# A change to a kernel

A Trainium2 kernel in Tile for eight cores. Each change is traced through the code before it is run; then its result is given, and at the end why.

## The inputs

From the reference program:

~~~python
D_MODEL = 1024
BATCH = 1
SEQ = 1024
DEPTH = 1
CHUNK = 64
HEAD_DIM = 64
SB_HEADS = 8
SB_WIDTH = SB_HEADS * HEAD_DIM
SW_Q_HEADS = 8
SW_KV_HEADS = 2
SW_GROUP = SW_Q_HEADS // SW_KV_HEADS
SW_WIDTH = SW_Q_HEADS * HEAD_DIM
SW_KV_WIDTH = SW_KV_HEADS * HEAD_DIM
WINDOW = 128
WINDOW_CHUNKS = WINDOW // CHUNK
Q_BLOCK = 128
N_BRANCH = 2
IN_WIDTH = 3 * SB_WIDTH + SW_WIDTH + 2 * SW_KV_WIDTH + N_BRANCH * D_MODEL
IN_SPLITS = (SB_WIDTH, 2 * SB_WIDTH, 3 * SB_WIDTH,
             3 * SB_WIDTH + SW_WIDTH,
             3 * SB_WIDTH + SW_WIDTH + SW_KV_WIDTH,
             3 * SB_WIDTH + SW_WIDTH + 2 * SW_KV_WIDTH,
             3 * SB_WIDTH + SW_WIDTH + 2 * SW_KV_WIDTH + D_MODEL)
PEER_HEADS = 8
PEER_NKEYS = 128
PEER_EXPERTS = PEER_NKEYS * PEER_NKEYS
PEER_QDIM = 256
PEER_HALF = PEER_QDIM // 2
PEER_TOPK = 16
PEER_BLOCK = 128
RMS_EPS = 1e-6
kernel_name = 'hybrid_sb_swa_peer_adaln_block'
_drawn_inputs = setup_float32
def setup_float32(seed: int = 0) -> dict:
    key = jax.random.key(0)
    ks = jax.random.split(key, 16)
    f32 = jnp.float32
    d = D_MODEL
    return {
        'x': jax.random.normal(ks[0], (BATCH, SEQ, d), f32),
        'c': jax.random.normal(ks[1], (BATCH, d), f32),
        'w_ada': jax.random.normal(ks[2], (DEPTH, d, 6 * d), f32) * d ** -0.5,
        'b_ada': jax.random.normal(ks[3], (DEPTH, 6 * d), f32) * 0.01,
        'norm1_g': 1.0 + 0.02 * jax.random.normal(ks[4], (DEPTH, d), f32),
        'w_in': jax.random.normal(ks[5], (DEPTH, d, IN_WIDTH), f32) * d ** -0.5,
        'sb_proj': jax.random.normal(ks[6], (DEPTH, SB_WIDTH, d), f32) * SB_WIDTH ** -0.5,
        'sw_proj': jax.random.normal(ks[7], (DEPTH, SW_WIDTH, d), f32) * SW_WIDTH ** -0.5,
        'sw_sinks': jax.random.normal(ks[8], (DEPTH, SW_Q_HEADS), f32),
        'w_out': jax.random.normal(ks[9], (DEPTH, d, d), f32) * d ** -0.5,
        'norm2_g': 1.0 + 0.02 * jax.random.normal(ks[10], (DEPTH, d), f32),
        'peer_wq': jax.random.normal(ks[11], (DEPTH, d, PEER_HEADS * PEER_QDIM), f32) * d ** -0.5,
        'peer_sub_keys': jax.random.normal(ks[12], (DEPTH, PEER_HEADS, 2, PEER_NKEYS, PEER_HALF), f32) * PEER_HALF ** -0.5,
        'peer_u': jax.random.normal(ks[13], (DEPTH, PEER_EXPERTS, d), f32) * d ** -0.5,
        'peer_v': jax.random.normal(ks[14], (DEPTH, PEER_EXPERTS, d), f32) * PEER_HEADS ** -0.5,
        'final_g': 1.0 + 0.02 * jax.random.normal(ks[15], (d,), f32),
    }
def setup_float32(seed=0):
    import zlib
    import numpy as np
    out = dict(_drawn_inputs(seed))
    spreads = {}
    factors = {'b_ada': 3.125,
     'norm1_g': 3.929,
     'sw_sinks': 187.392,
     'norm2_g': 10.487,
     'final_g': 22.541}
    for name, (base, spread) in spreads.items():
        noise = np.random.default_rng([zlib.crc32(name.encode()), seed]).standard_normal(out[name].shape)
        drawn = base * np.exp(spread * noise) if base else spread * noise
        out[name] = jnp.asarray(drawn.astype(out[name].dtype))
    for name, factor in factors.items():
        out[name] = (out[name] * factor).astype(out[name].dtype)
    return out
def setup_inputs():
    return {k: jnp.asarray(v).astype(jnp.bfloat16) for k, v in setup_float32(0).items()}
~~~

## The kernel

This version passes the check below.

~~~python
from concourse import mybir
import concourse.bass as bass
BF = mybir.dt.bfloat16
H = mybir.dt.float16
F = mybir.dt.float32
FR = mybir.dt.float32r
I32 = mybir.dt.int32
A = mybir.ActivationFunctionType
O = mybir.AluOpType
X = mybir.AxisListType.X
GROUPS = [list(range(8))]
NEG = -1.0e6
KB = 1024
CORES = ("core_a", "core_b", "hbm")
def input_shard_spec():
    return {
        "w_ada": (None, None, CORES),
        "b_ada": (None, CORES),
        "peer_u": (None, CORES, None),
        "peer_v": (None, CORES, None),
        "sw_sinks": (None, CORES),
    }
def kernel(tc, ins, outs):
    with tc.sbuf_pool(name="sb", bufs=1) as P, tc.psum_pool(name="ps", bufs=1) as PS:
        body(tc, ins, outs, P, PS)
def body(tc, ins, outs, P, PS, dbg=None, stop=None):
    nc = tc.nc
    v, s, g, pe = nc.vector, nc.scalar, nc.gpsimd, nc.tensor
    uid = [0]
    def T(shape, dt, kb, name):
        uid[0] += 1
        return P.tile(shape, dt, name=f"{name}_{uid[0]}", tag=f"{name}_{uid[0]}", offset=int(kb * KB))
    def PA(name, dt=F):
        return PS.tile([128, 1024], dt, name=name, tag="A", bufs=2)
    def PB(name, dt=F):
        return PS.tile([128, 512 if dt == F else 1024], dt, name=name, tag="B", bufs=2)
    def P1(name, tag, dt=F):
        return PS.tile([128, 512 if dt == F else 1024], dt, name=name, tag=tag, bufs=1)
    def exchange(out, in_, **kw):
        with tc.collective(replica_groups=GROUPS, shared_outs=[out], sems=1) as cc:
            (r,) = cc.sems
            inc = cc.remote_dma_broadcast_einops(out, in_, remote_sem=r, **kw)
            cc.wait_inc(r, inc, acquire=[out])
    ident = T([128, 128], BF, 168, "ident")
    identh = T([128, 128], H, 168.25, "identh")
    identf = T([128, 128], F, 168.5, "identf")
    sbmask = T([128, 128], BF, 169, "sbmask")
    swbias = T([128, 256], BF, 169.25, "swbias")
    iota_b = T([128, 128], BF, 169.75, "iota_b")
    modT = T([128, 8, 6], F, 170, "modT")
    smallv = T([128, 128], F, 170.25, "smallv")
    fg_b = T([128, 1024], BF, 170.75, "fg_b")
    g1_b = T([128, 1024], F, 172.75, "g1_b")
    E8 = T([8, 8, 128], FR, 176.75, "E8")
    x1 = T([128, 1024], F, 184.75, "x1")
    xown = T([128, 1024], BF, 188.75, "xown")
    nidx = T([128, 128], I32, 190.75, "nidx")
    payl = T([128, 50], I32, 191.25, "payl")
    gvec = T([128, 2, 8], F, 191.5, "gvec")
    pid = nc.sync.partition_id()
    kvh = pid // 4
    cvec = T([128, 8], BF, 166, "cvec")
    bada = T([1, 768], BF, 0, "bada")
    gb16 = T([8, 2, 128], BF, 1.5, "gb16")
    sink1 = T([128, 1], BF, 167.75, "sink1")
    wada = T([128, 8, 768], BF, 96, "wada")
    wb = T([128, 8, 640], BF, 128, "wb")
    nc.sync.dma_start(out=cvec[:], in_=ins["c"][0].rearrange("(p k) -> p k", k=8))
    nc.sync.dma_start(out=bada[:], in_=ins["b_ada"][:, :])
    wv = ins["w_ada"][0].rearrange("(p k) n -> p k n", k=8)
    for q in range(2):
        nc.sync.dma_start(out=wada[:, 4 * q:4 * q + 4, :], in_=wv[:, 4 * q:4 * q + 4, :])
    nc.sync.dma_start(out=gb16[:, 0, :], in_=ins["norm1_g"][0].rearrange("(k p) -> k p", p=128))
    nc.sync.dma_start(out=gb16[:, 1, :], in_=ins["norm2_g"][0].rearrange("(k p) -> k p", p=128))
    nc.sync.dma_start(out=sink1[:], in_=ins["sw_sinks"][0:1, 0:1].to_broadcast([128, 1]))
    wi = ins["w_in"][0].rearrange("(k p) n -> p k n", p=128)
    for hf in range(2):
        nc.sync.dma_start(out=xown[hf * 64:hf * 64 + 64, :], in_=ins["x"][0, bass.ds(pid * 64 + hf * 512, 64), :])
    cols = ((0, 64, pid * 64 + 1536), (64, 64, pid * 64), (128, 64, kvh * 64 + 2048), (192, 64, pid * 64 + 512),
            (256, 64, pid * 64 + 1024), (320, 64, kvh * 64 + 2176), (384, 128, pid * 128 + 2304), (512, 128, pid * 128 + 3328))
    for c0, n, src in cols[:4]:
        nc.sync.dma_start(out=wb[:, :, c0:c0 + n], in_=wi[:, :, bass.ds(src, n)])
    onesf = T([128, 128], F, 4, "onesf")
    zc = T([128, 128], F, 4.5, "zc")
    mf = T([128, 128], F, 5, "mf")
    iot = T([128, 128], F, 5.5, "iot")
    d0 = T([128, 256], F, 6, "d0")
    d1 = T([128, 256], F, 7, "d1")
    slopes = T([128, 8], F, 2.25, "slopes")
    slope = T([128, 1], F, 2.5, "slope")
    nhalf = smallv[:, 112:113]
    g.memset(nhalf, -0.5)
    g.memset(onesf[:], 1.0)
    g.affine_select(identf[:], onesf[:], pattern=[[-1, 128]], compare_op=O.is_equal, fill=0.0, base=0, channel_multiplier=1)
    v.tensor_copy(ident[:], identf[:])
    v.tensor_copy(identh[:], identf[:])
    g.memset(zc[:], 0.0)
    g.affine_select(mf[:], zc[:], pattern=[[-1, 128]], compare_op=O.is_gt, fill=NEG, base=0, channel_multiplier=1)
    v.tensor_copy(sbmask[:], mf[:])
    g.iota(iot[:], pattern=[[1, 128]], base=0, channel_multiplier=0, allow_small_or_imprecise_dtypes=True)
    v.tensor_copy(iota_b[:], iot[:])
    v.tensor_copy(E8[:], identf[0:8, 0:8].unsqueeze(2).to_broadcast([8, 8, 128]))
    for h in range(8):
        g.memset(slopes[:, h:h + 1], -8.0 * 2.0 ** (-(h + 1)))
    nc.sync.dma_start(out=slope[:], in_=slopes[:, bass.ds(pid, 1)])
    g.iota(nidx[:], pattern=[[1, 128]], base=0, channel_multiplier=0)
    off = 0
    for a in range(8):
        n = 16 // (a + 1)
        g.iota(payl[:, off:off + n], pattern=[[1, n]], base=16 * a, channel_multiplier=0)
        off += n
    g.iota(payl[:, 42:50], pattern=[[16, 8]], base=128, channel_multiplier=0)
    with tc.high_priority(offset=-300):
        g.iota(d0[:], pattern=[[-1, 256]], base=128, channel_multiplier=1, allow_small_or_imprecise_dtypes=True)
        v.tensor_scalar(d1[:], d0[:], -1.0, None, op0=O.mult)
        v.tensor_tensor(d0[:], d0[:], d1[:], O.max)
        v.tensor_scalar(d0[:], d0[:], slope[:, 0:1], None, op0=O.mult)
        v.memset(d0[0:64, 0:64], NEG)
        v.memset(d0[0:64, 192:256], NEG)
        v.memset(d0[64:128, 0:128], NEG)
        v.tensor_copy(swbias[:], d0[:])
    csf = T([128, 8], F, 166.25, "csf")
    csh = T([128, 8], H, 166.5, "csh")
    one1 = T([1, 1], H, 166.75, "one1")
    mymod = T([128, 6], F, 167, "mymod")
    s.activation(csf[:], cvec[:], A.Silu)
    v.tensor_copy(csh[:], csf[:])
    v.memset(one1[:], 1.0)
    ps_m = PB("ps_m")
    for j in range(6):
        for k in range(8):
            pe.matmul(ps_m[:, j:j + 1], wada[:, k, j * 128:(j + 1) * 128], csh[:, k:k + 1], start=(k == 0), stop=False)
        pe.matmul(ps_m[:, j:j + 1], bada[0:1, j * 128:(j + 1) * 128], one1[:], start=False, stop=True)
    v.tensor_copy(mymod[:], ps_m[:, 0:6])
    exchange(modT[:], mymod[:], repeat="R p j -> S p R j")
    mod = modT[:].rearrange("p r j -> p (r j)")
    ps_g = PB("ps_g", BF)
    for i in range(2):
        pe.transpose(ps_g[:, i * 8:i * 8 + 8], gb16[0:8, i, :], ident[0:8, 0:8])
    v.tensor_copy(gvec[:].rearrange("p a k -> p (a k)"), ps_g[:, 0:16])
    a1, a2 = smallv[:, 32:40], smallv[:, 40:48]
    v.scalar_tensor_tensor(a1, mod[:, 8:16], 1.0, gvec[:, 0, :], O.add, O.mult)
    v.scalar_tensor_tensor(a2, mod[:, 32:40], 1.0, gvec[:, 1, :], O.add, O.mult)
    ssc = smallv[:, 0:2]
    xn1 = T([128, 1024], H, 8, "xn1")
    hown = [T([128, 4, 128], H, 80 + n, "hown") for n in range(2)]
    hT = [T([128, 8, 4, 128], H, 112 + 8 * n, "hT") for n in range(2)]
    s.activation(xn1[:], xown[:], A.Square, scale=1.0 / 32.0, accum_out=ssc[:, 0:1])
    v.tensor_scalar(ssc[:, 1:2], ssc[:, 0:1], 1e-6, None, op0=O.add)
    g.tensor_tensor(ssc[:, 1:2], ssc[:, 1:2], nhalf, O.pow)
    v.tensor_scalar(xn1[:], xown[:], ssc[:, 1:2], None, op0=O.mult)
    pxs = [P1("pxa", "C", H), P1("pxb", "D", H)]
    for n in range(2):
        for k in range(4):
            b = n * 4 + k
            pe.transpose(pxs[k % 2][:, b * 128:(b + 1) * 128], xn1[:, b * 128:(b + 1) * 128], identh[:])
    for n in range(2):
        for k in range(4):
            b = n * 4 + k
            src = pxs[k % 2][:, b * 128:(b + 1) * 128]
            if k % 2 == 0:
                v.tensor_scalar(hown[n][:, k, :], src, a1[:, b:b + 1], mod[:, b:b + 1], op0=O.mult, op1=O.add)
            else:
                s.activation(hown[n][:, k, :], src, A.Identity, bias=mod[:, b:b + 1], scale=a1[:, b:b + 1])
    with tc.collective(replica_groups=GROUPS, shared_outs=[hT[0][:], hT[1][:]], sems=2) as cc:
        incs = [cc.remote_dma_broadcast_einops(hT[n][:], hown[n][:], remote_sem=cc.sems[n], repeat="R p k t -> S p R k t") for n in range(2)]
        for n in range(2):
            cc.wait_inc(cc.sems[n], incs[n], acquire=[hT[n][:]])
    E = mybir.EngineType
    ordered = dict(engines={E.PE, E.DVE, E.Activation, E.Pool})
    with tc.manual_schedule(engines={E.SP}):
        v.tensor_copy(wb[0:1, 0, 256:257], hown[1][0:1, 0, 0:1])
        for c0, n, src in cols[4:]:
            nc.sync.dma_start(out=wb[:, :, c0:c0 + n], in_=wi[:, :, bass.ds(src, n)])
        urs = []
        uv = ins["peer_u"][0].rearrange("(a p) d -> p a d", p=128)
        def uload(q):
            ur = T([128, 4, 1024], BF, (64, 72)[q % 2], "ur")
            if q < 2:
                g.tensor_copy(ur[0:1, 0, 0:1], hT[1][0:1, 0, 0, 0:1])
            nc.sync.dma_start(out=ur[:], in_=uv[:, 4 * q:4 * q + 4, :])
            urs.append(ur)
        uload(0)
        projs = [T([128, 4, 1024], BF, 138, "projs"), T([128, 4, 1024], BF, 176.75, "projs")]
        wo = T([128, 8, 1024], BF, 96, "wo")
        g.tensor_copy(projs[0][0:1, 0, 0:1], hT[1][0:1, 0, 0, 0:1])
        g.tensor_copy(wo[0:1, 0, 0:1], hT[1][0:1, 0, 0, 0:1])
        uload(1)
        for i, n in enumerate(("sb_proj", "sw_proj")):
            nc.sync.dma_start(out=projs[i][:], in_=ins[n][0].rearrange("(q p) n -> p q n", p=128))
        nc.sync.dma_start(out=wo[:], in_=ins["w_out"][0].rearrange("(k p) n -> p k n", p=128))
        nc.sync.dma_start(out=fg_b[:], in_=ins["final_g"][:].unsqueeze(0).to_broadcast([128, 1024]))
    row8 = T([8, 128], FR, 167.5, "row8")
    ps_t2 = PB("ps_t2")
    pe.transpose(ps_t2[0:8, 0:128], mod[:, 16:24], identf[:])
    v.tensor_copy(row8[:], ps_t2[0:8, 0:128])
    for n in range(2):
        ps_g1 = PB("ps_g1")
        for a in range(4):
            pe.matmul(ps_g1[:, a * 128:(a + 1) * 128], E8[:, 4 * n + a, :], row8[:], start=True, stop=True)
        s.mul(g1_b[:, n * 512:(n + 1) * 512], ps_g1[:], 0.5)
    qT = T([128, 1024], FR, 148, "qT")
    kT = [T([128, 1024], FR, 184.75, "kT"), T([128, 1024], FR, 152, "kT")]
    v.memset(kT[0][64:128, :].bitcast(F), 0.0)
    v.memset(kT[1][0:64, :].bitcast(F), 0.0)
    warm = smallv[:, 26:27]
    with tc.manual_schedule(**ordered):
        pps = {}
        for n in (0, 1):
            pp = PA("pp")
            for i in (1, 0):
                pps[i, n] = pp[:, i * 512:(i + 1) * 512]
        for m in range(2):
            for n in (0, 1):
                for i in (1, 0):
                    for k in range(4):
                        pe.matmul(pps[i, n].rearrange("p (a t) -> p a t", a=8), wb[:, 4 * m + k, i * 128:(i + 1) * 128],
                                  hT[m][:, :, k, 64 * n:64 * n + 64], start=(m == 0 and k == 0), stop=(m == 1 and k == 3))
        s.activation(warm, nhalf, A.Softplus)
        for n in (0, 1):
            ns = slice(n * 512, (n + 1) * 512)
            v.tensor_copy(kT[1][64:128, ns], pps[1, n][64:128])
            v.tensor_copy(kT[0][0:64, ns], pps[1, n][0:64])
            s.copy(qT[:, ns], pps[0, n])
    def zmm(j, tag="A"):
        z = PA("z") if tag == "A" else PB("z")
        W = 128 * (j + 1)
        for n in range((W + 511) // 512):
            c0, c1 = n * 512, min(W, n * 512 + 512)
            pe.matmul(z[:, c0:c1], qT[:, j * 128:(j + 1) * 128], kT[1][:, c0:c1], start=True, stop=True, skip_group_check=True)
            if c1 == W:
                pe.matmul(z[:, W - 128:W], ident[:], sbmask[:], start=False, stop=True, skip_group_check=True)
        return z, W
    sinkc = smallv[:, 48:49]
    v.tensor_copy(sinkc, sink1[:])
    mx, nm, den, es = smallv[:, 56:64], smallv[:, 64:72], smallv[:, 72:80], smallv[:, 80:88]
    pw = T([128, 8, 256], H, 0, "pw")
    pT = T([128, 8, 256], H, 4, "pT")
    vt = T([128, 8, 128], H, 156, "vt")
    gss = [T([128, 8, 2, 64], H, 158 + 2 * n, "gs") for n in range(2)]
    grs = [T([128, 8, 2, 64], H, 162 + 2 * n, "gr") for n in range(2)]
    UT = T([128, 16, 8, 128], BF, 32, "UT")
    Ls, zs, ats, scs = {}, {}, {}, {}
    def first(j):
        off = 8 * KB + 512 * sum(range(j + 2, 9))
        z, W = zmm(j)
        Ls[j] = T([128, W], F, off / KB, "L")
        s.activation(Ls[j][:], z[:, 0:W], A.Softplus, scale=0.125)
    def scan(j):
        L = Ls[j]
        v.tensor_tensor_scan(L[:, ::-1], L[:, ::-1], L[:, ::-1], 0.0, O.add, O.max)
    def second(j):
        zs[j] = zmm(j, "A" if j > 3 else "B")
    def wsub(j):
        z, W = zs[j]
        L = Ls[j]
        v.scalar_tensor_tensor(L[:], z[:, 0:W], 0.125, L[:], O.mult, O.subtract)
    def expw(j):
        ats[j] = T([128, 128 * (j + 1)], H, (28.25, 27.75, 27, 26, 26.25, 24.75, 23, 21)[j], "at")
        s.activation(ats[j][:], Ls[j][:], A.Exp)
    pvs = {}
    def values(hf, tag="D"):
        pv = P1("pv", tag)
        for m in range(2):
            for k in range(4):
                pe.matmul(pv[:].rearrange("p (a t) -> p a t", a=8), wb[:, 4 * m + k, 256:384], hT[m][:, :, k, 64 * hf:64 * hf + 64], start=(m == 0 and k == 0), stop=(m == 1 and k == 3))
        vT = T([128, 512], H, 95, "vT")
        s.copy(vT[:], pv[:])
        return vT
    def vturn(hf, vT, tag="D"):
        pv = P1("pv2", tag, H)
        for a in range(4):
            pe.transpose(pv[:, a * 128:(a + 1) * 128], vT[:, a * 128:(a + 1) * 128], identh[:])
        v.tensor_copy(vt[:, 4 * hf:4 * hf + 4, :].rearrange("p a d -> p (a d)"), pv[:, 0:512])
    def window(q):
        scw = P1("scw", "DC"[q % 2])
        sv = scw[:].rearrange("p (a n) -> p a n", n=256)
        scs[q] = sv
        for b in range(2):
            a = 2 * q + b
            qb = qT[:, a * 128:(a + 1) * 128]
            if a == 0:
                pe.matmul(sv[:, b, 0:128], qb, kT[0][:, 0:128], start=True, stop=True, skip_group_check=True)
                pe.matmul(sv[:, b, 128:256], qb, kT[0][:, 0:128], start=False, stop=True, skip_group_check=True)
            else:
                pe.matmul(sv[:, b, :], qb, kT[0][:, (a - 1) * 128:(a + 1) * 128], start=(b == 0), stop=True, skip_group_check=True)
            pe.matmul(sv[:, b, :], ident[:], swbias[:], start=False, stop=True, skip_group_check=True)
    def wmax(q):
        sv = scs[q]
        if q == 0:
            v.memset(sv[:, 0, 0:128], 8 * NEG)
        hs = slice(2 * q, 2 * q + 2)
        v.tensor_reduce(mx[:, hs], sv[:, :, :], X, O.max)
        v.tensor_scalar(mx[:, hs], mx[:, hs], 0.125, sinkc, op0=O.mult, op1=O.max)
        v.tensor_scalar(nm[:, hs], mx[:, hs], -1.0, None, op0=O.mult)
    def wexp(q):
        for b in range(2):
            a = 2 * q + b
            s.activation(pw[:, a, :], scs[q][:, b, :], A.Exp, bias=nm[:, a:a + 1], scale=0.125, accum_out=den[:, a:a + 1])
    def wnorm(hf):
        hs = slice(hf * 4, hf * 4 + 4)
        s.activation(es[:, hs], nm[:, hs], A.Exp, bias=sinkc, scale=1.0)
        v.tensor_tensor(den[:, hs], den[:, hs], es[:, hs], O.add)
        v.reciprocal(den[:, hs], den[:, hs])
        for a in range(hf * 4, hf * 4 + 4):
            (g if hf else v).tensor_scalar(pw[:, a, :], pw[:, a, :], den[:, a:a + 1], None, op0=O.mult)
    def wturn(hf):
        pt2 = PB("pt2", H)
        for b in range(8):
            pe.transpose(pt2[:, b * 128:(b + 1) * 128], pw[:, hf * 4 + b // 2, (b % 2) * 128:(b % 2 + 1) * 128], identh[:])
        v.tensor_copy(pT[:, hf * 4:hf * 4 + 4, :].rearrange("p a n -> p (a n)"), pt2[:])
    def turn(j):
        W = 128 * (j + 1)
        pt = PB("pt", H)
        for i in range(j + 1):
            pe.transpose(pt[:, i * 128:(i + 1) * 128], ats[j][:, i * 128:(i + 1) * 128], identh[:])
        atT = T([128, W], H, (30.75, 30.25, 29.5, 28.5, 9.5, 8, 29.5, 27.5)[j], "atT")
        (v.tensor_copy if j % 2 else s.copy)(atT[:, 0:W], pt[:, 0:W])
        return atT
    def outs_sb(j, atT, py):
        for i in range(j + 1):
            pe.matmul(py[0:64, (j % 4) * 128:(j % 4 + 1) * 128], vt[:, i, 0:64], atT[:, i * 128:(i + 1) * 128], start=(i == 0), stop=(i == j))
    def outs_sw(hf, py):
        for a in range(hf * 4, hf * 4 + 4):
            o = py[64:128, (a % 4) * 128:(a % 4 + 1) * 128]
            if a > 0:
                pe.matmul(o, vt[:, a - 1, 64:128], pT[:, a, 0:128], start=True, stop=False)
            pe.matmul(o, vt[:, a, 64:128], pT[:, a, 128:256], start=(a == 0), stop=True)
    def gates(i):
        n, j = i // 2, i % 2
        pv = PB("pvg")
        for m in range(2):
            for k in range(4):
                pe.matmul(pv[:].rearrange("p (a t) -> p a t", a=8), wb[:, 4 * m + k, 384 + 128 * j:512 + 128 * j],
                          hT[m][:, :, k, 64 * n:64 * n + 64], start=(m == 0 and k == 0), stop=(m == 1 and k == 3))
        return pv
    def gates2(i, pv):
        n, j = i // 2, i % 2
        s.activation(gss[n][:, :, j, :], pv[:].rearrange("p (a t) -> p a t", a=8), A.Tanh, scale=0.5)
    def uturn(i, tag="C"):
        pu = PB("pu", BF) if tag == "B" else P1("pu", tag, BF)
        for k in range(8):
            pe.transpose(pu[:, k * 128:(k + 1) * 128], urs[i // 4][:, i % 4, k * 128:(k + 1) * 128], ident[:])
        dst = UT[:, i, :, :].rearrange("p k e -> p (k e)")
        if i % 5 in (0, 2, 4):
            v.tensor_copy(dst, pu[:])
        else:
            s.copy(dst, pu[:])
    wqs = [T([128, 8, 1024], BF, 64, "wq"), T([128, 8, 1024], BF, 96, "wq")]
    wqv = ins["peer_wq"][0].rearrange("(k p) n -> p k n", p=128)
    h2h = T([128, 2, 8, 64], H, 146, "h2h")
    evs = [T([128, 8, 8, 64], H, 80, "every"), T([128, 8, 8, 64], H, 128, "every")]
    gS = [T([128, 16, 512], H, 112, "gS"), T([128, 16, 512], H, 80, "gS")]
    ss2 = smallv[:, 88:92]
    def ysend(hf, py):
        yT = T([128, 512], H, 95, "yT")
        s.copy(yT[:], py[:])
        ybuf = T([128, 8, 64], H, 166, "ybuf")
        exchange(ybuf[:], yT[:].rearrange("p (a t) -> p a t", t=64), rearrange="R p S t -> S p R t")
        return ybuf
    def merge(hf, ybuf):
        ys = T([128, 2, 4, 64], H, 167, "ys")
        for i in range(2):
            yv = ybuf[64 * i:64 * i + 64].rearrange("p (q b) t -> p b q t", b=2)
            v.tensor_copy(ys[0:64, i], yv[:, 0])
            v.tensor_copy(ys[64:128, i], yv[:, 1])
        psm = PA("psm")
        for i in range(2):
            for r in range(8):
                for q in range(4):
                    pe.matmul(psm[:, i * 512 + r * 64:i * 512 + r * 64 + 64], projs[i][:, q, r * 128:(r + 1) * 128], ys[:, i, q, :], start=(q == 0), stop=(q == 3))
        mm = [T([128, 8, 64], F, 88 + 2 * i, "mm") for i in range(2)]
        mT = T([128, 8, 64], H, 92, "mT")
        for i in range(2):
            v.scalar_tensor_tensor(mm[i][:], grs[hf][:, :, i, :], 1.0, psm[:, i * 512:(i + 1) * 512].rearrange("p (r t) -> p r t", r=8), O.add, O.mult)
        v.tensor_tensor(mT[:], mm[0][:], mm[1][:], O.add)
        return mT
    def project(hf, mT):
        hs = slice(hf * 64, hf * 64 + 64)
        xn2 = T([128, 1024], H, 93, "xn2")
        for n in range(2):
            cs = slice(n * 512, n * 512 + 512)
            po = PB("pso")
            for k in range(8):
                pe.matmul(po[hs, :], mT[:, k, :], wo[:, k, cs], start=(k == 0), stop=(k == 7))
            v.tensor_tensor(x1[hs, cs], po[hs, :], g1_b[hs, cs], O.mult)
            v.tensor_tensor(x1[hs, cs], x1[hs, cs], xown[hs, cs], O.add)
            s.activation(xn2[hs, cs], x1[hs, cs], A.Square, scale=1.0 / 32.0, accum_out=ss2[hs, n:n + 1])
        return xn2
    def norm2(hf, xn2):
        hs = slice(hf * 64, hf * 64 + 64)
        rs = ss2[hs, 3:4]
        v.tensor_scalar(rs, ss2[hs, 0:1], ss2[hs, 1:2], 1e-6, op0=O.add, op1=O.add)
        g.tensor_tensor(rs, rs, smallv[hs, 112:113], O.pow)
        v.tensor_scalar(xn2[hs, 0:512], x1[hs, 0:512], rs, None, op0=O.mult)
        s.activation(xn2[hs, 512:1024], x1[hs, 512:1024], A.Copy, scale=rs)
    def h2turn(hf, xn2, tags="CD"):
        hs = slice(hf * 64, hf * 64 + 64)
        phs = [P1("ph", tags[0], H), P1("ph", tags[1], H)] if tags != "BB" else [PB("ph", H), PB("ph", H)]
        for k in range(8):
            pe.transpose(phs[k % 2][:, k * 64:(k + 1) * 64], xn2[hs, k * 128:(k + 1) * 128], identh[hs, hs])
        for k in range(8):
            src = phs[k % 2][:, k * 64:(k + 1) * 64]
            if k % 2 == 0:
                v.tensor_scalar(h2h[:, hf, k, :], src, a2[:, k:k + 1], mod[:, 24 + k:25 + k], op0=O.mult, op1=O.add)
            else:
                s.activation(h2h[:, hf, k, :], src, A.Identity, bias=mod[:, 24 + k:25 + k], scale=a2[:, k:k + 1])
        exchange(evs[hf][:], h2h[:, hf], repeat="R p k t -> S p R k t")
    def speer(hf, e):
        pS = PA("pS")
        for b in range(2):
            o = pS[:, b * 512:(b + 1) * 512].rearrange("p (r t) -> p r t", r=8)
            for k in range(8):
                pe.matmul(o, UT[:, e + b, k, :], evs[hf][:, :, k, :], start=(k == 0), stop=(k == 7))
        s.activation(gS[hf][:, e:e + 2, :].rearrange("p e t -> p (e t)"), pS[:], A.Gelu)
    def wqload(q, dep):
        w = wqs[q // 2][:, :, (q % 2) * 512:(q % 2 + 1) * 512]
        g.tensor_copy(w[0:1, 0, 0:1], dep)
        nc.sync.dma_start(out=w, in_=wqv[:, :, q * 512:(q + 1) * 512])
    h = {}
    with tc.manual_schedule(engines={E.PE, E.DVE, E.Activation, E.Pool, E.SP}):
        first(3)
        first(2)
        scan(3)
        first(1)
        scan(2)
        first(0)
        scan(1)
        vT = values(0)
        scan(0)
        vturn(0, vT)
        window(1)
        first(7)
        second(3)
        wsub(3)
        wmax(1)
        first(6)
        second(2)
        wsub(2)
        window(0)
        first(5)
        second(1)
        wsub(1)
        wmax(0)
        first(4)
        second(0)
        wsub(0)
        expw(3)
        expw(2)
        g0 = gates(0)
        expw(1)
        expw(0)
        scan(7)
        wexp(1)
        wexp(0)
        h[3] = turn(3)
        gates2(0, g0)
        h[2] = turn(2)
        wnorm(0)
        g1 = gates(1)
        h[1] = turn(1)
        scan(6)
        h[0] = turn(0)
        py = P1("py", "D")
        outs_sb(3, h[3], py)
        outs_sb(2, h[2], py)
        wturn(0)
        gates2(1, g1)
        outs_sb(1, h[1], py)
        outs_sb(0, h[0], py)
        outs_sw(0, py)
        ybuf0 = ysend(0, py)
        exchange(grs[0][:], gss[0][:], rearrange="R p S j t -> S p R j t")
        window(3)
        scan(5)
        second(7)
        uturn(0, "B")
        wmax(3)
        scan(4)
        wsub(7)
        expw(7)
        vT = values(1)
        second(6)
        wexp(3)
        wsub(6)
        vturn(1, vT)
        expw(6)
        uturn(1)
        window(2)
        second(5)
        uturn(2)
        wsub(5)
        expw(5)
        wmax(2)
        wexp(2)
        h[7] = turn(7)
        second(4)
        wsub(4)
        expw(4)
        g2 = gates(2)
        wnorm(1)
        h[6] = turn(6)
        gates2(2, g2)
        g3 = gates(3)
        uturn(3)
        gates2(3, g3)
        mT = merge(0, ybuf0)
        for q in (2, 3):
            if q == 2:
                g.tensor_copy(urs[0][0:1, 0, 0:1], ybuf0[0:1, 0, 0:1])
            uload(q)
        h[5] = turn(5)
        xn2 = project(0, mT)
        uturn(4)
        h[4] = turn(4)
        norm2(0, xn2)
        uturn(5)
        wturn(1)
        h2turn(0, xn2, "BB")
        py = P1("py", "D")
        outs_sb(7, h[7], py)
        outs_sb(6, h[6], py)
        outs_sb(5, h[5], py)
        outs_sb(4, h[4], py)
        outs_sw(1, py)
        ybuf1 = ysend(1, py)
        exchange(grs[1][:], gss[1][:], rearrange="R p S j t -> S p R j t")
        for i in range(6, 16):
            uturn(i, "CBDB"[i % 4])
        for q in range(2):
            wqload(q, evs[0][0:1, 0, 0, 0:1])
        kraw = T([128, 16, 128], BF, 24, "kraw")
        nc.sync.dma_start(out=kraw[:], in_=ins["peer_sub_keys"][0].rearrange("h q n c -> n (h q) c"))
        for e in (0, 2):
            speer(0, e)
        mT = merge(1, ybuf1)
        speer(0, 4)
        xn2 = project(1, mT)
        for q in (2, 3):
            wqload(q, xn2[64:65, 0:1])
        speer(0, 6)
        norm2(1, xn2)
        speer(0, 8)
        h2turn(1, xn2)
        keyT = T([128, 16, 128], FR, 148, "keyT")
        for q in range(2):
            pk = P1("pk", "CD"[q], BF)
            for i in range(8):
                pe.transpose(pk[:, i * 128:(i + 1) * 128], kraw[:, q * 8 + i, :], ident[:])
            s.copy(keyT[:, q * 8:q * 8 + 8, :].rearrange("p a b -> p (a b)"), pk[:])
    for e in (10, 12, 14):
        speer(0, e)
    if stop == "x1":
        for n_, t_ in (("d_x1", x1), ("d_q", qT), ("d_k", kT), ("d_gr", gr), ("d_yb", ybuf)):
            dbg(n_, t_)
        return
    qf = T([128, 16, 128], FR, 4, "qf")
    sc = T([128, 16, 128], F, 12, "sc")
    sci = sc[:].bitcast(I32)
    sc2 = T([128, 16, 128], F, 20, "sc2")
    tv = T([128, 8, 2, 16], F, 28, "tv")
    tvf = tv[:].rearrange("p h q a -> p (h q) a")
    for q in range(4):
        pq = PB("pq")
        for i in range(4):
            hp = q * 4 + i
            for k in range(8):
                pe.matmul(pq[:, i * 128:(i + 1) * 128].rearrange("p (f t) -> p f t", f=2), wqs[hp // 8][:, k, (hp % 8) * 128:(hp % 8 + 1) * 128], h2h[:, :, k, :], start=(k == 0), stop=(k == 7))
        s.copy(qf[:, q * 4:q * 4 + 4, :].rearrange("p a b -> p (a b)"), pq[:])
        psc = P1("psc", "CD"[q % 2])
        for i in range(4):
            hp = q * 4 + i
            pe.matmul(psc[:, i * 128:(i + 1) * 128], qf[:, hp, :], keyT[:, hp, :], start=True, stop=True)
        v.scalar_tensor_tensor(
            sci[:, q * 4:q * 4 + 4, :], psc[:].bitcast(I32).rearrange("p (a b) -> p a b", a=4), -128,
            nidx[:].unsqueeze(1).to_broadcast([128, 4, 128]), O.bitwise_and, O.bitwise_or)
        for hp in range(q * 4, q * 4 + 4):
            v.max(tvf[:, hp, 0:8], sc[:, hp, :])
            v.match_replace(sc2[:, hp, :], tvf[:, hp, 0:8], sc[:, hp, :], -1e30)
            v.max(tvf[:, hp, 8:16], sc2[:, hp, :])
    ii = T([128, 256], I32, 29, "ii")
    idxf = T([128, 8, 2, 16], F, 30, "idxf")
    v.tensor_single_scalar(ii[:], tv[:].bitcast(I32).rearrange("p h q a -> p (h q a)"), 127, O.bitwise_and)
    v.tensor_copy(idxf[:].rearrange("p h q a -> p (h q a)"), ii[:])
    cand = T([128, 8, 50], F, 4, "cand")
    cand2 = T([128, 8, 50], F, 5.75, "cand2")
    off = 0
    for a in range(8):
        n = 16 // (a + 1)
        v.tensor_tensor(cand[:, :, off:off + n], tv[:, :, 0, a:a + 1].to_broadcast([128, 8, n]), tv[:, :, 1, 0:n], O.add)
        off += n
    v.tensor_tensor(cand[:, :, 42:50], tv[:, :, 0, 8:16], tv[:, :, 1, 0:1].to_broadcast([128, 8, 8]), O.add)
    candi = cand[:].bitcast(I32)
    v.scalar_tensor_tensor(candi, candi, -256, payl[:].unsqueeze(1).to_broadcast([128, 8, 50]), O.bitwise_and, O.bitwise_or)
    bv = T([128, 8, 16], F, 7.5, "bv")
    for h in range(8):
        v.max(bv[:, h, 0:8], cand[:, h, :])
        v.match_replace(cand2[:, h, :], bv[:, h, 0:8], cand[:, h, :], -1e30)
        v.max(bv[:, h, 8:16], cand2[:, h, :])
    ex = T([128, 8, 16], F, 8, "ex")
    gd = smallv[:, 96:104]
    v.tensor_tensor(ex[:], bv[:], bv[:, :, 0:1].to_broadcast([128, 8, 16]), O.subtract)
    s.activation(ex[:], ex[:], A.Exp)
    v.tensor_reduce(gd, ex[:], X, O.add)
    v.reciprocal(gd, gd)
    ijg = T([128, 3, 128], F, 10.5, "ijg")
    v.tensor_tensor(ijg[:, 2, :].rearrange("p (h k) -> p h k", h=8), ex[:], gd.unsqueeze(2).to_broadcast([128, 8, 16]), O.mult)
    bi = T([128, 2, 128], I32, 8.5, "bi")
    rk = T([128, 2, 128], F, 9.5, "rk")
    bvi = bv[:].bitcast(I32).rearrange("p h k -> p (h k)")
    v.tensor_single_scalar(bi[:, 0, :], bvi, 0xF0, O.bitwise_and)
    v.tensor_single_scalar(bi[:, 1, :], bvi, 0x0F, O.bitwise_and)
    v.tensor_copy(rk[:], bi[:])
    sel = T([128, 16, 128], BF, 12, "sel")
    for w in range(2):
        rv = rk[:, w, :].rearrange("p (h k) -> p h k", h=8)
        for a in range(16):
            v.scalar_tensor_tensor(
                sel[:, a, :].rearrange("p (h k) -> p h k", h=8), rv, float(16 * a if w == 0 else a),
                idxf[:, :, w, a:a + 1].to_broadcast([128, 8, 16]), O.is_equal, O.mult)
        v.tensor_tensor(sel[:, 0:8, :], sel[:, 0:8, :], sel[:, 8:16, :], O.add)
        v.tensor_tensor(sel[:, 0:4, :], sel[:, 0:4, :], sel[:, 4:8, :], O.add)
        v.tensor_tensor(sel[:, 0:2, :], sel[:, 0:2, :], sel[:, 2:4, :], O.add)
        v.tensor_tensor(ijg[:, w, :], sel[:, 0, :], sel[:, 1, :], O.add)
    ijgT = T([128, 3, 128], F, 166, "ijgT")
    pij = PB("pij")
    for w in range(3):
        pe.transpose(pij[:, w * 128:(w + 1) * 128], ijg[:, w, :], identf[:])
    v.tensor_copy(ijgT[:].rearrange("p a b -> p (a b)"), pij[:, 0:384])
    Vs = [T([128, 8, 1024], BF, 64, "V"), T([128, 8, 1024], BF, 96, "V")]
    vv = ins["peer_v"][0].rearrange("(a p) d -> p a d", p=128)
    for q in range(4):
        nc.sync.dma_start(out=Vs[q // 2][:, (q % 2) * 4:(q % 2) * 4 + 4, :], in_=vv[:, q * 4:q * 4 + 4, :])
    grecv = [T([128, 8, 16, 64], H, 144, "grecv"), T([128, 8, 16, 64], H, 128, "grecv")]
    for hf in range(2):
        gsend = T([128, 8, 16, 64], H, 16 * hf, "gsend")
        gsv = gsend[:].rearrange("p s i t -> p (s i) t")
        for tg in range(16):
            oa = T([128, 4, 128], H, 160 + 1 * (tg % 3), "oa")
            ob = T([128, 4, 128], H, 163 + 1 * (tg % 3), "ob")
            for u in range(4):
                t = hf * 64 + tg * 4 + u
                v.tensor_scalar(oa[:, u, :], iota_b[:], ijgT[:, 0, t:t + 1], ijgT[:, 2, t:t + 1], op0=O.is_equal, op1=O.mult)
                (g if u % 2 else v).tensor_scalar(ob[:, u, :], iota_b[:], ijgT[:, 1, t:t + 1], None, op0=O.is_equal)
            pg = PB("pg1")
            for u in range(4):
                pe.matmul(pg[:, u * 128:(u + 1) * 128], ob[:, u, :], oa[:, u, :], start=True, stop=True)
            dst = gsv[:, :, tg * 4:tg * 4 + 4].rearrange("p n t -> p t n")
            s.copy(dst, pg[:].rearrange("p (t n) -> p t n", t=4))
        if hf == 0:
            exchange(grecv[0][:], gsend[:], rearrange="R p S i t -> S p R i t")
    for e in range(0, 16, 2):
        speer(1, e)
    exchange(grecv[1][:], gsend[:], rearrange="R p S i t -> S p R i t")
    ov = outs[0][0].rearrange("(h r t) d -> h t r d", r=8, h=2)
    def weigh(hf):
        for e in range(16):
            w = gS[hf][:, e, :].rearrange("p (r t) -> p r t", r=8)
            v.tensor_tensor(w, w, grecv[hf][:, :, e, :], O.mult)
    x2s = [T([128, 1024], F, 160, "x2")] * 2
    ofs = [T([128, 1024], BF, 164, "of")] * 2
    xgs = [T([128, 1024], F, 32, "xg")] * 2
    s3 = smallv[:, 104:112]
    oalls = [T([128, 8, 1024], BF, 40, "oall")] * 2
    def produce(hf, gq):
        ysend = T([128, 8, 2, 64], H, 8 * hf + 2 * gq, "ysend")
        yr = T([128, 8, 2, 64], H, 16 + 8 * hf + 2 * gq, "yr")
        for b in range(2):
            dt = 2 * gq + b
            pV = P1("pV", "CD"[b])
            for e in range(16):
                pe.matmul(pV[:], Vs[e // 8][:, e % 8, dt * 128:(dt + 1) * 128], gS[hf][:, e, :], start=(e == 0), stop=(e == 15))
            dst = ysend[:, :, b, :]
            src = pV[:].rearrange("p (r t) -> p r t", r=8)
            if b == 0:
                v.tensor_scalar(dst, src, mod[:, 40 + dt:41 + dt], None, op0=O.mult)
            else:
                s.activation(dst, src, A.Copy, scale=mod[:, 40 + dt:41 + dt])
        exchange(yr[:], ysend[:], rearrange="R p S k t -> S p R k t")
        return yr
    def consume(hf, gq, yr):
        hs = slice(hf * 64, hf * 64 + 64)
        cs = slice(gq * 256, (gq + 1) * 256)
        x2, of, xg, oall = x2s[hf], ofs[hf], xgs[hf], oalls[hf]
        for w in (4, 2, 1):
            v.tensor_tensor(yr[:, 0:w], yr[:, 0:w], yr[:, w:2 * w], O.add)
        po = PB("po", H)
        for b in range(2):
            pe.transpose(po[hs, b * 128:(b + 1) * 128], yr[:, 0, b, :], identh[:])
        v.tensor_tensor(x2[hs, cs], po[hs, 0:256], x1[hs, cs], O.add)
        s.activation(of[hs, cs], x2[hs, cs], A.Square, scale=1.0 / 32.0, accum_out=s3[hs, gq:gq + 1])
        v.tensor_tensor(xg[hs, cs], x2[hs, cs], fg_b[hs, cs], O.mult)
        if gq == 3:
            v.tensor_reduce(s3[hs, 4:5], s3[hs, 0:4], X, O.add)
            v.tensor_scalar(s3[hs, 4:5], s3[hs, 4:5], 1e-6, None, op0=O.add)
            g.tensor_tensor(s3[hs, 4:5], s3[hs, 4:5], smallv[hs, 112:113], O.pow)
            v.tensor_scalar(of[hs, 0:640], xg[hs, 0:640], s3[hs, 4:5], None, op0=O.mult)
            s.activation(of[hs, 640:1024], xg[hs, 640:1024], A.Copy, scale=s3[hs, 4:5])
            exchange(oall[hs], of[hs, :], repeat="R p n -> S p R n")
            nc.sync.dma_start(out=ov[hf], in_=oall[hs])
    weigh(0)
    with tc.manual_schedule(**ordered):
        held = None
        for hf in range(2):
            for gq in range(4):
                yr = produce(hf, gq)
                if held is not None:
                    consume(*held)
                else:
                    weigh(1)
                held = (hf, gq, yr)
        consume(*held)
~~~

## The check

Each version is built for the chip and then run in the instruction-level simulator with its race detector on. The run must end, and the outputs must be finite and agree with the reference within bounds. A version can fail by a data race, a semaphore race, a deadlock, NaN or inf, wrong values, a read of memory that it has not written, or a refusal by the build. The simulator fills memory that was never written with NaN and refuses most reads of bytes that still belong to an earlier tile. Tile gives a tile its slot at its first write; tiles of one tag take their slots in the order in which the code first writes them, while other ready work may be reordered; a deadlock over slots is found when the kernel is built. The race detector takes semaphore waits and drains, with what follows from them, as order. Queue order serves between TensorE's matmuls and transposes, except in the row-tile case below; on another engine it does not order a compute instruction's write after an earlier compute instruction's read, whatever the distance. It also counts as data races, when nothing orders them, two engines on one PSUM bank and 32-partition quadrant, reads included; two matmuls from different row tiles of one tiling mode into one bank and quadrant; and two Pool instructions in which different Q7 cores both read or both write the same 16 partitions, the cores being counted from each operand's start partition. A wait on an engine's compute instruction covers its earlier compute instructions. Most reads of SBUF or PSUM bytes last written under another tensor's name are refused, padding included.

## Change 1, to the kernel above

~~~diff
--- before.py
+++ after.py
@@ -259,16 +259,16 @@
         ats[j] = T([128, 128 * (j + 1)], H, (28.25, 27.75, 27, 26, 26.25, 24.75, 23, 21)[j], "at")
         s.activation(ats[j][:], Ls[j][:], A.Exp)
     pvs = {}
-    def values(hf, tag="D"):
-        pv = P1("pv", tag)
+    def values(hf):
+        pv = PA("pv")[:, 0:512]
         for m in range(2):
             for k in range(4):
-                pe.matmul(pv[:].rearrange("p (a t) -> p a t", a=8), wb[:, 4 * m + k, 256:384], hT[m][:, :, k, 64 * hf:64 * hf + 64], start=(m == 0 and k == 0), stop=(m == 1 and k == 3))
+                pe.matmul(pv.rearrange("p (a t) -> p a t", a=8), wb[:, 4 * m + k, 256:384], hT[m][:, :, k, 64 * hf:64 * hf + 64], start=(m == 0 and k == 0), stop=(m == 1 and k == 3))
         vT = T([128, 512], H, 95, "vT")
-        s.copy(vT[:], pv[:])
+        s.copy(vT[:], pv)
         return vT
-    def vturn(hf, vT, tag="D"):
-        pv = P1("pv2", tag, H)
+    def vturn(hf, vT):
+        pv = PB("pv2", H)
         for a in range(4):
             pe.transpose(pv[:, a * 128:(a + 1) * 128], vT[:, a * 128:(a + 1) * 128], identh[:])
         v.tensor_copy(vt[:, 4 * hf:4 * hf + 4, :].rearrange("p a d -> p (a d)"), pv[:, 0:512])
@@ -315,7 +315,7 @@
         for i in range(j + 1):
             pe.transpose(pt[:, i * 128:(i + 1) * 128], ats[j][:, i * 128:(i + 1) * 128], identh[:])
         atT = T([128, W], H, (30.75, 30.25, 29.5, 28.5, 9.5, 8, 29.5, 27.5)[j], "atT")
-        (v.tensor_copy if j % 2 else s.copy)(atT[:, 0:W], pt[:, 0:W])
+        (v.tensor_copy if j < 4 or j % 2 else s.copy)(atT[:, 0:W], pt[:, 0:W])
         return atT
     def outs_sb(j, atT, py):
         for i in range(j + 1):
@@ -328,21 +328,21 @@
             pe.matmul(o, vt[:, a, 64:128], pT[:, a, 128:256], start=(a == 0), stop=True)
     def gates(i):
         n, j = i // 2, i % 2
-        pv = PB("pvg")
+        pv = PA("pvg")[:, 0:512]
         for m in range(2):
             for k in range(4):
-                pe.matmul(pv[:].rearrange("p (a t) -> p a t", a=8), wb[:, 4 * m + k, 384 + 128 * j:512 + 128 * j],
+                pe.matmul(pv.rearrange("p (a t) -> p a t", a=8), wb[:, 4 * m + k, 384 + 128 * j:512 + 128 * j],
                           hT[m][:, :, k, 64 * n:64 * n + 64], start=(m == 0 and k == 0), stop=(m == 1 and k == 3))
         return pv
     def gates2(i, pv):
         n, j = i // 2, i % 2
-        s.activation(gss[n][:, :, j, :], pv[:].rearrange("p (a t) -> p a t", a=8), A.Tanh, scale=0.5)
-    def uturn(i, tag="C"):
+        s.activation(gss[n][:, :, j, :], pv.rearrange("p (a t) -> p a t", a=8), A.Tanh, scale=0.5)
+    def uturn(i, tag="C", eng=None):
         pu = PB("pu", BF) if tag == "B" else P1("pu", tag, BF)
         for k in range(8):
             pe.transpose(pu[:, k * 128:(k + 1) * 128], urs[i // 4][:, i % 4, k * 128:(k + 1) * 128], ident[:])
         dst = UT[:, i, :, :].rearrange("p k e -> p (k e)")
-        if i % 5 in (0, 2, 4):
+        if (eng or ("v" if i % 5 in (0, 2, 4) else "s")) == "v":
             v.tensor_copy(dst, pu[:])
         else:
             s.copy(dst, pu[:])
@@ -356,7 +356,11 @@
         yT = T([128, 512], H, 95, "yT")
         s.copy(yT[:], py[:])
         ybuf = T([128, 8, 64], H, 166, "ybuf")
-        exchange(ybuf[:], yT[:].rearrange("p (a t) -> p a t", t=64), rearrange="R p S t -> S p R t")
+        with tc.collective(replica_groups=GROUPS, shared_outs=[ybuf[:], grs[hf][:]], sems=2) as cc:
+            i0 = cc.remote_dma_broadcast_einops(ybuf[:], yT[:].rearrange("p (a t) -> p a t", t=64), remote_sem=cc.sems[0], rearrange="R p S t -> S p R t")
+            i1 = cc.remote_dma_broadcast_einops(grs[hf][:], gss[hf][:], remote_sem=cc.sems[1], rearrange="R p S j t -> S p R j t")
+            cc.wait_inc(cc.sems[0], i0, acquire=[ybuf[:]])
+            cc.wait_inc(cc.sems[1], i1, acquire=[grs[hf][:]])
         return ybuf
     def merge(hf, ybuf):
         ys = T([128, 2, 4, 64], H, 167, "ys")
@@ -426,106 +430,104 @@
         scan(2)
         first(0)
         scan(1)
-        vT = values(0)
-        scan(0)
-        vturn(0, vT)
         window(1)
         first(7)
+        scan(0)
+        wmax(1)
         second(3)
+        first(6)
         wsub(3)
-        wmax(1)
-        first(6)
+        window(0)
         second(2)
+        first(5)
         wsub(2)
-        window(0)
-        first(5)
+        wmax(0)
         second(1)
+        first(4)
         wsub(1)
-        wmax(0)
-        first(4)
         second(0)
         wsub(0)
+        vT = values(0)
+        wexp(1)
+        wexp(0)
         expw(3)
         expw(2)
         g0 = gates(0)
         expw(1)
         expw(0)
         scan(7)
-        wexp(1)
-        wexp(0)
+        vturn(0, vT)
+        wnorm(0)
         h[3] = turn(3)
+        h[2] = turn(2)
+        h[1] = turn(1)
+        h[0] = turn(0)
         gates2(0, g0)
-        h[2] = turn(2)
-        wnorm(0)
+        wturn(0)
         g1 = gates(1)
-        h[1] = turn(1)
-        scan(6)
-        h[0] = turn(0)
         py = P1("py", "D")
         outs_sb(3, h[3], py)
         outs_sb(2, h[2], py)
-        wturn(0)
-        gates2(1, g1)
         outs_sb(1, h[1], py)
         outs_sb(0, h[0], py)
         outs_sw(0, py)
+        gates2(1, g1)
         ybuf0 = ysend(0, py)
-        exchange(grs[0][:], gss[0][:], rearrange="R p S j t -> S p R j t")
+        uturn(0, "C", "s")
+        scan(6)
+        second(7)
+        uturn(1, "B", "s")
         window(3)
+        wsub(7)
+        uturn(2, "C", "s")
+        vT = values(1)
         scan(5)
-        second(7)
-        uturn(0, "B")
+        second(6)
         wmax(3)
+        wsub(6)
+        expw(7)
+        wexp(3)
+        expw(6)
+        vturn(1, vT)
+        mT = merge(0, ybuf0)
+        uload(2)
+        h[7] = turn(7)
+        xn2 = project(0, mT)
         scan(4)
-        wsub(7)
-        expw(7)
-        vT = values(1)
-        second(6)
-        wexp(3)
-        wsub(6)
-        vturn(1, vT)
-        expw(6)
-        uturn(1)
+        second(5)
         window(2)
-        second(5)
-        uturn(2)
         wsub(5)
         expw(5)
+        norm2(0, xn2)
         wmax(2)
-        wexp(2)
-        h[7] = turn(7)
         second(4)
+        h2turn(0, xn2, "BB")
         wsub(4)
         expw(4)
+        wexp(2)
+        uturn(3)
+        h[6] = turn(6)
+        wnorm(1)
         g2 = gates(2)
-        wnorm(1)
-        h[6] = turn(6)
+        h[5] = turn(5)
+        g3 = gates(3)
         gates2(2, g2)
-        g3 = gates(3)
-        uturn(3)
-        gates2(3, g3)
-        mT = merge(0, ybuf0)
-        for q in (2, 3):
-            if q == 2:
-                g.tensor_copy(urs[0][0:1, 0, 0:1], ybuf0[0:1, 0, 0:1])
-            uload(q)
-        h[5] = turn(5)
-        xn2 = project(0, mT)
         uturn(4)
         h[4] = turn(4)
-        norm2(0, xn2)
+        gates2(3, g3)
         uturn(5)
-        wturn(1)
-        h2turn(0, xn2, "BB")
         py = P1("py", "D")
         outs_sb(7, h[7], py)
         outs_sb(6, h[6], py)
         outs_sb(5, h[5], py)
         outs_sb(4, h[4], py)
+        uturn(6)
+        wturn(1)
+        uturn(7, "B")
         outs_sw(1, py)
+        uload(3)
         ybuf1 = ysend(1, py)
-        exchange(grs[1][:], gss[1][:], rearrange="R p S j t -> S p R j t")
-        for i in range(6, 16):
+        for i in range(8, 16):
             uturn(i, "CBDB"[i % 4])
         for q in range(2):
             wqload(q, evs[0][0:1, 0, 0, 0:1])
@@ -538,9 +540,8 @@
         xn2 = project(1, mT)
         for q in (2, 3):
             wqload(q, xn2[64:65, 0:1])
+        norm2(1, xn2)
         speer(0, 6)
-        norm2(1, xn2)
-        speer(0, 8)
         h2turn(1, xn2)
         keyT = T([128, 16, 128], FR, 148, "keyT")
         for q in range(2):
@@ -548,8 +549,6 @@
             for i in range(8):
                 pe.transpose(pk[:, i * 128:(i + 1) * 128], kraw[:, q * 8 + i, :], ident[:])
             s.copy(keyT[:, q * 8:q * 8 + 8, :].rearrange("p a b -> p (a b)"), pk[:])
-    for e in (10, 12, 14):
-        speer(0, e)
     if stop == "x1":
         for n_, t_ in (("d_x1", x1), ("d_q", qT), ("d_k", kT), ("d_gr", gr), ("d_yb", ybuf)):
             dbg(n_, t_)
~~~

### Trace

1. The diff, hunk by hunk.
 - `values` takes a [128,1024] F tile of tag A (bufs 2) and uses half. `vturn` takes tag B. Both used tag D before.
 - `turn`: for j < 4 the evacuation goes to VectorE.
 - `gates`/`gates2`: tag A instead of B. `uturn` gains `eng`.
 - `ysend`: one collective with two semaphores carries ybuf and grs[hf]; the separate grs exchange goes.
 - The manual block (PE, DVE, Activation, Pool, SP) is reordered. It touches tags A, B, C, D, the UT rows and the ur tiles at 64 and 72 KiB. The `urs[0]` guard copy goes.
 - Tail: `speer(0, 8)` leaves the block, and the loop `for e in (10, 12, 14): speer(0, e)` goes.

2. The `values` slice: 512 F columns are one 2 KiB bank of a two-bank A tile. Eight matmuls write it, and `s.copy(vT[:], pv)` reads the same 512 columns. `gates` has the same shape with a Tanh reader. Each matmul output stays within one bank, so the operands are legal.

3. Tag B in `vturn`: [128,1024] H is 2 KiB, and four transposes fill columns 0 to 511, which are exactly what the copy reads. H transposes write an H tile, so the output keeps the input dtype. This closes.

4. `ysend`: are both sources written in time? yT is written by `s.copy` just before. gss[0] needs `gates2(0, g0)` and `gates2(1, g1)`, and both stand before `ysend(0, py)`. For hf = 1, `gates2(2, g2)` and `gates2(3, g3)` precede `ysend(1, py)`. Each transfer has its own semaphore with its own `wait_inc`, so no wait can be met by the other's increments.

5. First part of the reordered block, tags A and B. A: first(3), first(2), first(1), first(0), first(7), first(6), first(5), first(4), values(0), gates(0), gates(1). Each `first` is read by a Softplus issued next to it, values(0) by its copy, and g0 and g1 by Tanh. At gates(0) the older live A tile is values(0)'s, already copied. B: second(3), second(2), second(1), second(0), then pv2, pt of turn(3), turn(2), turn(1) and turn(0), and pt2 of wturn(0). wsub(3) stands before second(1), which would need the third slot, and wsub(2) before second(0). No wait in this part points forward.

6. Tags C and D in the first part: window(q) uses `"DC"[q % 2]`, so window(1) has C and window(0) has D. wmax(1), wmax(0), wexp(1) and wexp(0) all stand before `py` takes D and before `uturn(0, "C", "s")` takes C. py is read by the copy in ysend(0). This closes.

7. Now C in the middle part. The printed order is: `uturn(0, "C", "s")`, scan(6), second(7), `uturn(1, "B", "s")`, `window(3)`, wsub(7), `uturn(2, "C", "s")`, `vT = values(1)`, scan(5), second(6), `wmax(3)`, wsub(6), expw(7), `wexp(3)`. window(3) gives `"DC"[1]`, which is C, and C has bufs=1. scw is first written by window(3)'s matmuls, after pu of uturn(0) is released by its `s.copy`. Which tile holds C when uturn(2) begins? It is scw of window(3), whose remaining readers are `v.tensor_reduce` in wmax(3) and both `s.activation(pw[:, a, :], scs[q][:, b, :], A.Exp, ...)` in wexp(3).

8. Can those readers run before uturn(2)? The PE transposes of uturn(2) write the new C tile, so they wait for scw's release, hence for wexp(3). wexp(3) is on Activation. uturn(2) is called with `eng="s"`, so its evacuation `s.copy(dst, pu[:])` is on Activation too, and it was traced before wexp(3). The block is `manual_schedule` over PE, DVE, Activation, Pool and SP, so Activation keeps the written order. The Trainium skill's PSUM page says the ScalarE queue is strict FIFO.

9. The cycle: transposes of uturn(2) wait for wexp(3) to release C; wexp(3) stands behind the `s.copy` of uturn(2); that copy waits for the transposes of uturn(2). Could a second slot open it? P1 passes bufs=1, and `tag="C"` is the same tag that window(3) used. Could tag B or D be meant? Only `tag == "B"` takes PB; here it is C. Could the order be relaxed? Not in this manual block, which lists Activation. There is a second loop as well: wexp(3) needs nm from wmax(3), but DVE is not the blocker, since the Activation loop alone is closed.

10. The old order for comparison: window(3), wmax(3), wexp(3), and only then uturn(1) on C, so scw was released by earlier Activation work. The new order moves one C allocation between the writer and its readers.

11. uload(2) now precedes uturn(3), which still reads urs[0] at 64 KiB. A release depends on all accessors, so that DMA waits for the PE reads of uturn(3). Its first consumer, uturn(8), stands later. This adds a wait on SP and no obvious cycle.

12. Tail: speer(0, e) now runs for e = 0, 2, 4, 6 only. That writes gS[0] rows 0 to 7, bytes 112 to 120 KiB. `weigh(0)` loops `for e in range(16)` and reads rows 8 to 15, at 120 to 128 KiB, where hT[1] stood. No printed line writes those rows before that read, so this is a second fault, a stale read, reached only if the kernel builds and runs that far.

13. Ranking: the slot cycle on C is certain on every schedule, because both ends lie on Activation in a fixed order, and it is found when the kernel is built. The unwritten half of gS[0] would show only in simulation, much later. The forecast is a deadlock over tag C at `uturn(2, "C", "s")`, between window(3) and wexp(3).

Verdict before the run: it deadlocks (chance of passing: 2 in 100).

### Result

The version deadlocked.

~~~text
concourse.bass_interp.DeadlockException: Deadlock detected!
Tile ur_90_745 (needed by I-746, InstDMACopy from kernel.py::181) is waiting for a slot of tag 'ur_90' (without tag= or offset=, a tile's tag is its name) of pool 'sb' (bufs=1); live tiles on the bytes of that tag's free slots: ur_40_299.
Tile pu_627 (needed by I-628, InstMatmult from kernel.py::343) is waiting for a slot of tag 'C' of pool 'ps' (bufs=1); all of that tag's slots are held by scw_621.
If the tiles on a line above must be live at the same time, raise bufs= for their tag or give some of them another tag.
If tiles on the same bytes must be live at the same time, give one of them other bytes, for example with offset= or a larger ring window.
Core 0, ins I-629, InstMatmult from kernel.py::343 deadlocked waiting for instruction I-628, InstMatmult from kernel.py::343 to start in instruction I-629
Core 0, ins I-630, InstMatmult from kernel.py::343 deadlocked waiting for instruction I-629, InstMatmult from kernel.py::343 to start in instruction I-630
Core 0, ins I-632, InstMatmult from kernel.py::343 deadlocked waiting for instruction I-631, InstMatmult from kernels/tile_own_5
~~~

## Trying a fix

Steps 7 to 9 found it: `pu_627` (I-628) is `uturn(2, "C", "s")`'s tile, and `scw_621` is `window(3)`'s. Step 11 covers `ur_90_745` (I-746), `uload(2)`'s tile waiting for `ur_40_299`, read until `uturn(3)`. Step 12's missing `speer` rows need restoring too.

~~~diff
--- before.py
+++ after.py
@@ -480,5 +480,5 @@
         window(3)
         wsub(7)
-        uturn(2, "C", "s")
+        uturn(2, "B", "s")
         vT = values(1)
         scan(5)
@@ -491,5 +491,4 @@
         vturn(1, vT)
         mT = merge(0, ybuf0)
-        uload(2)
         h[7] = turn(7)
         xn2 = project(0, mT)
@@ -507,4 +506,5 @@
         wexp(2)
         uturn(3)
+        uload(2)
         h[6] = turn(6)
         wnorm(1)
@@ -550,4 +550,6 @@
                 pe.transpose(pk[:, i * 128:(i + 1) * 128], kraw[:, q * 8 + i, :], ident[:])
             s.copy(keyT[:, q * 8:q * 8 + 8, :].rearrange("p a b -> p (a b)"), pk[:])
+    for e in (8, 10, 12, 14):
+        speer(0, e)
     if stop == "x1":
         for n_, t_ in (("d_x1", x1), ("d_q", qT), ("d_k", kT), ("d_gr", gr), ("d_yb", ybuf)):
~~~

With tag B, `uturn(2)` needs only the slot of `wturn(0)`, copied earlier on VectorE, so `wexp(3)` can free C. `uload(2)` now follows the last reader of `urs[0]`. The four restored `speer` calls fill rows 8 to 15 of `gS[0]`. A recount of A, B, C and D finds no other backward wait. The main risk is a fault in the reordered block that the deadlock hid. Chance of passing: 82 in 100.

The patched version passed the check.

The pass shows that with the four edits together the version builds and passes the check; the `speer` edit restores values and has no part in the deadlock. The patched version was not run on a chip. The patch cures the fault. It gives up tag C for `uturn(2)`, the place of `uload(2)` before `project(0)`, and the removal of four `speer(0, e)` calls, now outside the block. The `uload(2)` move was not run alone, so its need is unproven. Placing `uturn(2)` after `wexp(3)` on tag C would also take it out of the loop; that was not run.

## Why change 1 failed

The rule that decides the case comes from the code and the message: a tag with bufs=1 cannot take a new tile while the old tile's last reader is queued behind the new tile's own reader on an engine that keeps the written order. The earlier kernel ran `wexp(3)` before `uturn(1)`, its first `uturn` on C.

On a chip. The build stops while the instructions are being ordered, so no program exists and nothing reaches a chip.

The trace in hindsight. The forecast was right, and steps 7 to 9 decided it.

Step 9 says "There is a second loop as well". There is none through `wmax(3)`: it needs only `window(3)` and the VectorE work before it, `scan(5)` included, none of which waits for `uturn(2)`.

Step 5 names the wrong tile at `gates(0)`. The older A tile there is that of `first(4)`, whose Softplus stands earlier; the slot of `values(0)` goes to `gates(1)`, after its copy. Its conclusion is not affected.

Step 11's extra wait appears in the message. `uturn(2)` and `uturn(3)` still have to read `urs[0]`; the first is the blocked TensorE work and the second lies behind it, so the wait is likely a consequence. Whether it could block alone is not run.

Step 12's second fault is real in the printed code, though the build stopped before it could show. The patched version writes those rows again, with `for e in (8, 10, 12, 14)`.

To carry over. When a manually ordered block is reshuffled, list for each single-slot PSUM tag its holders and last readers, and check that the old holder's last reader neither stands behind, on an engine that keeps the written order, nor waits for, even through other engines, work that needs the new holder.
